# A change to a kernel

A Trainium2 kernel in raw Bass. Each change is traced through the code before it is run; then its result is given, and at the end why.

## The inputs

From the reference program:

~~~python
D_MODEL = 1024
BATCH = 1
SEQ = 256
DEPTH = 2
N_MIXERS = 2
CONV_WIDTH = 3
MLA_HEADS = 8
Q_LORA = 384
KV_LORA = 256
QK_NOPE = 128
QK_ROPE = 64
QK_HEAD = QK_NOPE + QK_ROPE
V_HEAD = 128
ROPE_THETA = 10000.0
ATTN_BLOCK = 128
PEER_HEADS = 8
PEER_KEYS = 128
PEER_EXPERTS = PEER_KEYS * PEER_KEYS
PEER_DKEY = 256
PEER_HALF = PEER_DKEY // 2
PEER_TOPK = 16
PEER_CHUNK = 128
NORM_EPS = 1e-6
kernel_name = "hybrid_shortconv_mla_peer_adaln"
_drawn_inputs = setup_inputs
def setup_inputs(seed: int = 0) -> dict:
    key = jax.random.key(seed)
    ks = jax.random.split(key, 24)
    f32 = jnp.float32
    n_conv = (DEPTH + N_MIXERS - 1) // N_MIXERS
    n_mla = DEPTH // N_MIXERS
    D = D_MODEL
    def nrm(k, shape, std):
        return jax.random.normal(k, shape, f32) * std
    def gain(k, shape):
        return 1.0 + 0.02 * jax.random.normal(k, shape, f32)
    x = jax.random.normal(ks[0], (BATCH, SEQ, D), f32)
    c = jax.random.normal(ks[1], (BATCH, D), f32)
    positions = jnp.broadcast_to(jnp.arange(SEQ, dtype=jnp.int32)[None, :], (BATCH, SEQ))
    return {
        "x": x,
        "c": c,
        "positions": positions,
        "tok_norm": gain(ks[2], (DEPTH, D)),
        "ch_norm": gain(ks[3], (DEPTH, D)),
        "ada_w": nrm(ks[4], (DEPTH, D, 6 * D), 0.5 * D ** -0.5),
        "ada_b": nrm(ks[5], (DEPTH, 6 * D), 0.02),
        "conv_in_w": nrm(ks[6], (n_conv, D, 3 * D), D ** -0.5),
        "conv_w": nrm(ks[7], (n_conv, CONV_WIDTH, D), CONV_WIDTH ** -0.5),
        "conv_out_w": nrm(ks[8], (n_conv, D, D), D ** -0.5),
        "mla_in_w": nrm(ks[9], (n_mla, D, Q_LORA + KV_LORA + QK_ROPE), D ** -0.5),
        "q_a_norm": gain(ks[10], (n_mla, Q_LORA)),
        "kv_a_norm": gain(ks[11], (n_mla, KV_LORA)),
        "q_b_w": nrm(ks[12], (n_mla, Q_LORA, MLA_HEADS * QK_HEAD), Q_LORA ** -0.5),
        "kv_b_w": nrm(ks[13], (n_mla, KV_LORA, MLA_HEADS * (QK_NOPE + V_HEAD)), KV_LORA ** -0.5),
        "q_norm": gain(ks[14], (n_mla, QK_HEAD)),
        "k_norm": gain(ks[15], (n_mla, QK_HEAD)),
        "mla_out_w": nrm(ks[16], (n_mla, MLA_HEADS * V_HEAD, D), (MLA_HEADS * V_HEAD) ** -0.5),
        "peer_q_w": nrm(ks[17], (DEPTH, D, PEER_HEADS * PEER_DKEY), D ** -0.5),
        "peer_subkeys": nrm(ks[18], (DEPTH, PEER_HEADS, 2, PEER_KEYS, PEER_HALF), PEER_HALF ** -0.5),
        "peer_u": nrm(ks[19], (DEPTH, PEER_EXPERTS, D), D ** -0.5),
        "peer_v": nrm(ks[20], (DEPTH, PEER_EXPERTS, D), 0.5),
    }
def setup_inputs(seed=0):
    import zlib
    import numpy as np
    out = dict(_drawn_inputs(seed))
    spreads = {}
    factors = {'tok_norm': 3.017,
     'ch_norm': 19.67,
     'q_a_norm': 8.0,
     'kv_a_norm': 8.0,
     'q_norm': 8.0,
     'k_norm': 8.0}
    for name, (base, spread) in spreads.items():
        noise = np.random.default_rng([zlib.crc32(name.encode()), seed]).standard_normal(out[name].shape)
        drawn = base * np.exp(spread * noise) if base else spread * noise
        out[name] = __import__('jax').numpy.asarray(drawn.astype(out[name].dtype))
    for name, factor in factors.items():
        out[name] = (out[name] * factor).astype(out[name].dtype)
    return out
~~~

## The kernel

This version passes the check below. Parts that the changes do not touch are left out, as marked.

~~~python
from contextlib import ExitStack
import numpy as np
import concourse.bass as bass
from concourse import mybir
F32 = mybir.dt.float32
F32R = mybir.dt.float32r
BF16 = mybir.dt.bfloat16
F16 = mybir.dt.float16
U32 = mybir.dt.uint32
I32 = mybir.dt.int32
ALU = mybir.AluOpType
ACT = mybir.ActivationFunctionType
AX = mybir.AxisListType
P = 128
D = 1024
KB = D // P
T = 256
TT = T // P
HEADS = 8
Q_LORA, KV_LORA, ROPE, NOPE, VH = 384, 256, 64, 128, 128
HALF_ROPE = ROPE // 2
QB, KVB = Q_LORA // P, KV_LORA // P
KEYS, TOPK = 128, 16
PAIRS = 2 * HEADS
SEL = HEADS * TOPK
EPS = 1e-6
QK_HEAD = NOPE + ROPE
RAW = 4
HI, LO = 4, 2
HI_LEAD = HI - 1
ADA = 4
ADA_FIRST = 40
QUART = KEYS // 4
AHEAD = QUART
GT = 16
DUP = 4
SEARCH = [p for h in range(0, HEADS, 2) for p in [("q", 2 * h + i) for i in range(4)] + [("u", h // 2)]]
EARLY = HEADS // 2
POOL_AHEAD = 3
TURN = (9, 13)
SCATTER = 15
FIRST = KEYS // 8
def groups_after(j):
    n = AHEAD - EARLY - SCATTER
    return range((j - SCATTER) * FIRST // n, (j - SCATTER + 1) * FIRST // n)
QUAD = 4
CANDS = 64
CAND_ROWS = ((0, 0, 1, 16), (16, 1, 3, 8), (40, 4, 4, 4), (56, 8, 8, 1))
G_SCALE = 2.0 ** 14
NEG = -3.0e38
C_ID, C_ONE, C_MASK = 0, 128, 256
C_HEAD = 640
C_GROUP = C_HEAD + 15
C_FIRST = C_GROUP + 12
C_SPREAD = C_FIRST + 8
C_FREQ = C_SPREAD + 2 * P
C_N = C_FREQ + 1
V_TOK, V_CH, V_ADAB, V_CONV, V_QA, V_KVA, V_QN, V_KN = 0, 16, 32, 128, 152, 155, 157, 160
V_N = 164
STAGES = [("conv_in", 24), ("conv_out", 8), ("sel0", 20), ("ahead0", 28), ("mix0", 192), ("last0", 32),
# ... lines 61 to 71 left out
WIDTHS = {BASE["q_b"] + _j: 2 * Q_LORA for _j in range(6)} | {BASE["k_b"] + _j: 2 * KV_LORA for _j in range(4)}
TWO_PI = 2.0 * np.pi
# ... lines 74 to 76 left out
ROUND = 12582912.0
def program(nc, xT_in, c_in, pos_in, vec_in, con_in, ada_in, pan_in, key_in, iota_in, u_in, v_in, out):
    ctx = ExitStack()
    with ctx:
        def sb(name, shape, dt=F32):
            return ctx.enter_context(nc.sbuf_tensor(name, shape, dt))
        def sem(name):
            return ctx.enter_context(nc.semaphore(name))
# ... lines 85 to 87 left out
        eps = sb("eps", [P, 1])
        crow = sb("crow", [P, D])
# ... lines 90 to 119 left out
        rms = ring_g[:, 4096:4608]
        rstd = ring_g[:, 4608:5120]
# ... lines 122 to 125 left out
        ada = arena[:, 10240:10240 + ADA * D].rearrange("p (a d) -> p a d", d=D)
        sq = arena[:, 0:2048]
# ... lines 128 to 170 left out
        banks = lambda b, n: ctx.enter_context(nc.psum_tensor(f"bank{b}", [P, n * 512], F32))
# ... lines 172 to 174 left out
        PAN = ps[0:2]
        STAT = ps[2]
        SC = ps[3:5]
        TR = ps[5:7]
        OV = ps[7]
        YB = ps[2:6]
        GB = ps[6:8]
        BC = [ps[b] for b in (0, 1, 3, 4, 5, 6)]
        silu_c = pair[:]
# ... lines 184 to 187 left out
        ident = con[:, C_ID:C_ID + P]
        ones = con[:, C_ONE:C_ONE + P]
# ... lines 190 to 196 left out
        hi_done = sem("panel_hi_ready")
        lo_done = sem("panel_lo_ready")
        pan_done = sem("panel_multiplied")
        evac = {n: sem(f"evacuated_{n}") for n, _ in STAGES}
        ada_landed = [sem(f"ada_landed{i}") for i in range(ADA)]
        ada_used = sem("ada_rows_used")
        ada1_landed = sem("ada1_landed")
        ada1_used = sem("ada1_used")
        ada_seen = sem("ada_slot_seen_free")
        s_silu = sem("silu_c_ready")
        s_c = sem("c_landed")
        rstd0 = sem("first_rstd_ready")
        by_rstd = sem("x_by_rstd_ready")
        gains0 = sem("first_gains_ready")
        by_gain = sem("x_by_gain_ready")
        x_ready = sem("x_ready")
        sq_ready = sem("squares_ready")
        sum_ready = sem("square_sums_ready")
        rms_ready = sem("rms_ready")
        sq_block = sem("block_squares_ready")
        sq_summed = sem("square_blocks_summed")
        scaled = sem("x_scaled")
        norm_hi = sem("normalised_hi_ready")
        norm_ready = sem("normalised_split")
        f32_ready = sem("activations_f32_ready")
# ... lines 222 to 272 left out
        def ring(stage, j, unroll=0, it=0):
            i = BASE[stage] + j
            step = unroll // RAW * 16
            return i % RAW, i % LO, it * step + 16 * (i // RAW + 1), it * unroll + (i + 1)
        @block.sync
        def _(sp):
            def load(src, index, stage, j, unroll=0, it=0, width=D):
                slot, _, _, n = ring(stage, j, unroll, it)
                sp.wait_ge(lo_done, n)
                sp.dma_start(raw[:, slot, 0:width], src[bass.ds(index, 1), :, 0:width].rearrange("o p n -> p (o n)")
                             ).then_inc(landed[slot], 16)
            def load_panel(stage, j, unroll=0, it=0, width=D):
                load(pan_in, it * unroll + (DENSE[stage] + j), stage, j, unroll, it, width)
            def load_ada(n, row, slot):
                sp.wait_ge(ada_used, n + 1)
                sp.dma_start(ada[:, slot, :], ada_in[bass.ds(row, 1)].rearrange("o p n -> p (o n)")
                             ).then_inc(ada_landed[slot], 16)
            def load_experts(l):
                k0 = KEYS * l
# ... lines 292 to 297 left out
                    for j in range(4):
                        load(u_in, it * 4 + (k0 + EARLY + j), f"ahead{l}", j, 4, it)
                for q in range(3):
                    with sp.Fori(0, 8) as it:
                        for e in range(4):
                            v = k0 + q * QUART + e
                            load(u_in, it * 4 + (v + AHEAD), f"mix{l}", 64 * q + 2 * e, 8, it)
                            load(v_in, it * 4 + v, f"mix{l}", 64 * q + 2 * e + 1, 8, it)
                with sp.Fori(0, 8) as it:
                    for j in range(4):
                        load(v_in, it * 4 + (k0 + 3 * QUART + j), f"last{l}", j, 4, it)
            sp.dma_start(crow[:], c_in.partition_broadcast(P)).then_inc(s_c, 16)
            for j in range(2):
                load_ada(j, KB + j, j)
            sp.dma_start(xT[:], xT_in).then_inc(s_const, 16)
            for j in range(2, ADA):
                load_ada(j, KB + j, j)
            sp.dma_start(con[:, 0:C_MASK], con_in[:, 0:C_MASK]).then_inc(s_const, 16)
            sp.dma_start(vec[:], vec_in).then_inc(s_const, 16)
            for j in range(ADA, KB):
                load_ada(j, KB + j, j % ADA)
            for j in range(2):
                load_panel("conv_in", j)
            for j in range(KB):
                load_ada(KB + j, j, j % ADA)
            for j in range(2, RAW):
                load_panel("conv_in", j)
            with sp.Fori(0, 2) as it:
                for b in range(4):
                    for j in range(3):
                        load_ada(it * 12 + (16 + 3 * b + j), it * 12 + (16 + 3 * b + j), (3 * b + j) % ADA)
                    for j in range(3):
                        load_panel("conv_in", 3 * b + j + RAW, 12, it)
            for j in range(4):
                load_panel("conv_out", RAW + j)
            sp.dma_start(keys, key_in[0]).then_inc(s_key, 16)
            load_experts(0)
            for j in range(RAW):
                load_panel("mla_in", j)
            sp.wait_ge(x_ready, 2)
            sp.dma_start(posi, pos_in.partition_broadcast(P)).then_inc(s_pos, 16)
            for j in range(RAW, 7):
                load_panel("mla_in", j)
# ... lines 341 to 356 left out
        def _(pe):
            def product(bank, slots, col0, kb, act0, acts=norm_act):
                for k in range(kb):
                    w = slice(col0 + k * P, col0 + (k + 1) * P)
                    pe.matmul(bank, w_hi[:, slots[0], w], acts[0][act0 + k], start=(k == 0), stop=False)
                    pe.matmul(bank, w_hi[:, slots[0], w], acts[1][act0 + k], start=False, stop=False)
                    last = pe.matmul(bank, w_lo[:, slots[1], w], acts[0][act0 + k], start=False, stop=(k == kb - 1))
                return last
            def wait_panel(stage, j, unroll=0, it=0):
                slots = wait_split(stage, j, unroll, it)
                pe.wait_ge(evac[stage], it * unroll + (j + 1))
                return slots
            def first_pair(hi, lo, count, slots, acts=norm_act):
                for half, p in [(half, p) for half in range(2) for p in range(2)]:
                    s = slots[p]
                    for k in range(half * KB // 2, (half + 1) * KB // 2):
                        if p == 0:
                            pe.wait_ge(hi, count + k + 1)
                        w = slice(k * P, (k + 1) * P)
                        pe.matmul(PAN[p][:, 0:T], w_hi[:, s[0], w], acts[0][k], start=(k == 0), stop=False)
                        pe.matmul(PAN[p][:, 0:T], w_lo[:, s[1], w], acts[0][k], start=False, stop=False)
                for p, s in enumerate(slots):
                    for k in range(KB):
                        if p == 0:
                            pe.wait_ge(lo, count + k + 1)
                        w = slice(k * P, (k + 1) * P)
                        mm = pe.matmul(PAN[p][:, 0:T], w_hi[:, s[0], w], acts[1][k], start=False, stop=(k == KB - 1))
                    mm.then_inc(pan_done, 1)
            def full_panel(stage, j, unroll=0, it=0, acts=norm_act):
                slots = wait_panel(stage, j, unroll, it)
                product(PAN[j % 2][:, 0:T], slots, 0, KB, 0, acts).then_inc(pan_done, 1)
            def square_sums(n):
                for t in range(TT):
                    pe.wait_ge(sq_ready, n - 1 + t + 1)
                    for k in range(KB):
                        mm = pe.matmul(STAT[:, t * P:(t + 1) * P], ones, sq[:, t * D + k * P:t * D + (k + 1) * P],
                                       start=(k == 0), stop=(k == KB - 1))
                mm.then_inc(sum_ready, 1)
            def block_square_sum(n):
                pe.wait_ge(sq_summed, n // 2)
                pe.matmul(STAT[:, 0:T], ones, sq_sum, start=True, stop=False)
                pe.wait_ge(sq_block, KB * n // 2)
                pe.matmul(STAT[:, 0:T], ones, sq[:, (KB - 1) * T:KB * T], start=False, stop=True).then_inc(sum_ready, 1)
            def wait_split(stage, j, unroll, it):
                slot, lo_slot, _, n = ring(stage, j, unroll, it)
                pe.wait_ge(lo_done, n + RAW)
                return slot, lo_slot
            def wait_u(l, stage, j, unroll, it, nth):
                slots = wait_split(stage, j, unroll, it)
                pe.wait_ge(pan_read[l], nth)
                return slots
            def u_panel(l, stage, j, unroll, it, nth, bank):
                product(bank[:, 0:T], wait_u(l, stage, j, unroll, it, nth), 0, KB, 0).then_inc(pan_done, 1)
            def v_panel(stage, j, unroll, it, par, e):
                slots = wait_split(stage, j, unroll, it)
                for t in range(TT):
                    a = slice(e * T + t * P, e * T + (t + 1) * P)
                    for wt, parts in ((wt_hi, (0, 1)), (wt_lo, (0,))):
                        for v in parts:
                            for n in range(2):
                                mm = pe.matmul(YB[2 * t + n][:], wt[:, par, a], (w_hi, w_lo)[v][:, slots[v], n * 512:(n + 1) * 512],
                                               start=False, stop=False, skip_group_check=True)
                mm.then_inc(pan_done, 1)
            def scatter_side(l, par, count):
                pe.wait_ge(hot_ready, count)
                pe.wait_ge(g_read, count + 1)
                hb = hot_b[:, par, :].rearrange("p (t b) -> p t b", t=GT)
                hg = hot_g[:, par, :].rearrange("p (t a) -> p t a", t=GT)
                for t in range(GT):
                    o = t % (GT // 2) * 2 * QUART
                    mm = pe.matmul(GB[t // (GT // 2)][:, o:o + 2 * QUART], hb[:, t, :], hg[:, t, :], start=True,
                                   stop=True)
                mm.then_inc(g_done, 1)
            def scatter(l, par, count):
                pe.wait_ge(hot_ready, count)
                pe.wait_ge(g_read, count)
                hb = hot_b[:, par, :].rearrange("p (t b) -> p t b", t=GT)
                hg = hot_g[:, par, :].rearrange("p (t x a) -> p t x a", x=2, t=GT)
                for t in range(GT):
                    for x in range(2):
                        mm = pe.matmul(GB[par][:, t * QUART:(t + 1) * QUART], hb[:, t, :], hg[:, t, x, :],
                                       start=(x == 0), stop=(x == 1))
                mm.then_inc(g_done, 1)
# ... lines 440 to 442 left out
                def scores(i, h, p):
                    pe.wait_ge(pan_read[l], i + 3)
                    pe.wait_ge(sc_used, 16 * l + 2 * h + p + 1)
                    for t in range(TT):
                        mm = pe.matmul(SC[p][:, t * P:(t + 1) * P], q_sb[:, p, t * P:(t + 1) * P],
                                       keys[:, (2 * h + p) * KEYS:(2 * h + p + 1) * KEYS], start=True, stop=True)
                    mm.then_inc(sc_done, 1)
# ... lines 450 to 456 left out
                def turn(t):
                    pe.wait_ge(dec_done, TT * l + t + 1)
                    for n, src in enumerate((eab[:, (2 * t) * SEL:(2 * t + 1) * SEL],
                                             eab[:, (2 * t + 1) * SEL:(2 * t + 2) * SEL], gate[:, t, :])):
                        mm = pe.transpose(GB[t][:, n * P:(n + 1) * P], src, ident)
                    mm.then_inc(idx_done, 1)
# ... lines 463 to 494 left out
            def latent_sums(bank, n, k0, blocks):
                pe.wait_ge(lat_sq, n)
                for k in range(blocks):
                    mm = pe.matmul(bank[:, 0:T], ones, sqn[:, (k0 + k) * T:(k0 + k + 1) * T],
                                   start=(k == 0), stop=(k == blocks - 1))
                mm.then_inc(lat_sum, 1)
            def head_sums(bank, n, nope, rope):
                pe.wait_ge(head_sq, n)
                for h in range(HEADS):
                    pe.matmul(bank[0:HEADS, 0:T], con[:, C_HEAD + 7 - h:C_HEAD + 15 - h], nope[:, h * T:(h + 1) * T],
                              start=(h == 0), stop=False)
                for i, (src, c) in enumerate(rope):
                    mm = pe.matmul(bank[0:HEADS, 0:T], con[:, c:c + HEADS], src, start=False,
                                   stop=(i == len(rope) - 1))
                mm.then_inc(head_sum, 1)
            def attention():
# ... lines 511 to 533 left out
                for n, bank in enumerate((SC[0], SC[1], TR[0], TR[1])):
                    for k in range(KVB):
# ... lines 536 to 539 left out
                        mm = pe.matmul(bank[:], act_hi[:, a], w_lo[:, lo_slots[k], w], start=False, stop=(k == KVB - 1))
                mm.then_inc(pan_done, 2)
                head_sums(STAT, 2, sqk, [(sqkr[:, x * T:(x + 1) * T], C_FIRST) for x in range(2)])
                for i in range(10):
# ... lines 544 to 551 left out
                    for e in range(2):
# ... lines 553 to 557 left out
                        mm = pe.matmul(BC[i % len(BC)][:, e * T:(e + 1) * T], w, r, start=True, stop=True)
                    mm.then_inc(bc_done, 1)
                pe.wait_ge(qz_ready, 1)
                pe.wait_ge(qk_ready, 1)
                for i in range(HEADS + 3):
                    if i < HEADS:
# ... lines 564 to 566 left out
                        for t, (c0, c1) in enumerate(((0, P), (P, 3 * P))):
# ... lines 568 to 570 left out
                            for x in range(2):
                                z0 = (2 * h + x) * T + t * P
                                k0 = (2 * x + h // 4) * T
                                mm = pe.matmul(o, qz[:, z0:z0 + P], rot[:, k0:k0 + n], start=False, stop=(x == 1))
                        mm.then_inc(s_done, 1)
                    if 2 <= i <= HEADS + 1:
                        h = i - 2
# ... lines 578 to 580 left out
                        for b in range(3):
                            mm = pe.transpose(TR[h % 2][:, b * P:(b + 1) * P], s_sb[:, h % 3, b * P:(b + 1) * P], ident)
                        mm.then_inc(p_tr, 1)
                    if i >= 3:
                        h = i - 3
# ... lines 586 to 589 left out
                        v0, v1 = vv[:, h * VH:(h + 1) * VH], vv[:, D + h * VH:D + (h + 1) * VH]
                        pe.matmul(o[:, 0:P], v0, pT[:, h % 2, 0:P], start=True, stop=True)
                        pe.matmul(o[:, P:2 * P], v0, pT[:, h % 2, P:2 * P], start=True, stop=False)
                        pe.matmul(o[:, P:2 * P], v1, pT[:, h % 2, 2 * P:3 * P], start=False, stop=True
                                  ).then_inc(o_done, 1)
                pe.wait_ge(o_copied, HEADS)
                with pe.Fori(0, 2) as it:
                    for j in range(4):
                        full_panel("mla_out", j, 4, it)
            pe.sem_inc(pan_done, HI)
            pe.sem_inc(g_done, 2)
            pe.wait_ge(s_const, 48)
            square_sums(1)
            first_pair(norm_hi, norm_ready, 0, [wait_panel("conv_in", p) for p in range(2)])
            for j in range(2, 24):
                full_panel("conv_in", j)
            first_pair(conv_hi, conv_split, 0, [wait_panel("conv_out", p) for p in range(2)], conv_act)
            for j in range(2, 8):
                full_panel("conv_out", j, acts=conv_act)
            peer(0)
            attention()
            peer(1)
        @block.scalar
        def _(act):
            def split_hi(stage, j, unroll=0, it=0):
                slot, _, count, n = ring(stage, j, unroll, it)
                width = D if unroll else WIDTHS.get(BASE[stage] + j, D)
                act.wait_ge(landed[slot], count)
                act.wait_ge(pan_done, n)
                nc.scalar.copy(w_hi[:, slot, 0:width], raw[:, slot, 0:width]).then_inc(hi_done, 1)
            def split_act(n, c0, width):
                act.wait_ge(f32_ready, n)
                nc.scalar.copy(act_hi[:, c0:c0 + width], lat[:, c0:c0 + width]).then_inc(act_hi_ready, 1)
            def warm(func):
                nc.scalar.activation(warm_to[:], eps[:], func)
            def squares(t):
                by_block = lambda a, w: a.rearrange("p (k t) -> p k t", t=w)
                nc.scalar.activation(by_block(sq[:, t * D:(t + 1) * D], P), by_block(xT[:], T)[:, :, t * P:(t + 1) * P],
                                     ACT.Square).then_inc(sq_ready, 1)
            def rms_of(n):
                act.wait_ge(sum_ready, n)
                nc.scalar.activation(rms[:, 0:T], STAT[:, 0:T], ACT.Sqrt, bias=eps[:], scale=1.0 / D
                                     ).then_inc(rms_ready, 1)
            def normalise(n, l, s0):
                for k in range(KB):
                    act.wait_ge(scaled, KB * (n - 1) + k + 1)
                    c = l * 48 + s0 * KB + k
                    nc.scalar.activation(act_hi[:, k * T:(k + 1) * T], act32[:, k * T:(k + 1) * T],
                                         ACT.Identity, bias=mod[:, c:c + 1]).then_inc(norm_hi, 1)
            def conv_high(k):
                act.wait_ge(conv_gated, k + 1 if k < KB // 2 else KB)
                if k >= KB // 2 + 2:
                    act.wait_ge(conv_split, k - 1)
                nc.scalar.copy(conv_act[0][k], conv_ps[k]).then_inc(conv_hi, 1)
            def residual_panels(stage, after):
                warm(ACT.Sqrt)
                for i in range(KB):
                    act.wait_ge(evac[stage], i + 3)
                    c = slice(i * T, (i + 1) * T)
                    nc.scalar.activation(sq[:, c], xT[:, c], ACT.Square).then_inc(sq_block, 1)
                    split_hi(*((stage, i + HI_LEAD) if i + HI_LEAD < KB else (after, i + HI_LEAD - KB)))
            def gelu(l, stage, j, unroll, it, bank, slot):
                act.wait_ge(pan_done, ring(stage, j, unroll, it)[3] + HI)
                nc.scalar.activation(ring_g[:, bass.ds(slot * T, T)], bank[:, 0:T], ACT.Gelu).then_inc(pan_read[l], 1)
            def copy_gates(quarter, par, count, token0):
                act.wait_ge(g_done, count + 2)
                g = arena[:, quarter % 2 * QUART * T:(quarter % 2 + 1) * QUART * T].rearrange("p (a t) -> p a t", t=T)
                nc.scalar.copy(g[:, :, bass.ds(token0, GT)], GB[par][:].rearrange("p (t a) -> p a t", a=QUART)
                               ).then_inc(g_read, 1)
            def copy_first(quarter, count, token0):
                act.wait_ge(g_done, count + 2)
                g = arena[:, quarter % 2 * QUART * T:(quarter % 2 + 1) * QUART * T].rearrange("p (a t) -> p a t", t=T)
                for n in range(2):
                    i = nc.scalar.copy(g[:, :, bass.ds(token0 + n * (GT // 2), GT // 2)],
                                       GB[n][:].rearrange("p (t x a) -> p x a t", x=2, a=QUART)[:, 0])
                i.then_inc(g_first, 1)
            def split_weighted(par, count):
                act.wait_ge(w_mul, count)
                nc.scalar.copy(wt_hi[:, par, :], w32[:]).then_inc(wt_hi_ready, 1)
            def peer(l):
                rms_of(2 * l + 2)
# ... lines 671 to 673 left out
                for i, (kind, n) in enumerate(SEARCH):
                    split_hi(f"sel{l}", i + HI_LEAD)
                    if kind == "q":
                        act.wait_ge(pan_done, ring(f"sel{l}", i)[3] + HI)
                        nc.scalar.copy(q_sb[:, n % 2, :], PAN[i % 2][:, 0:T]).then_inc(pan_read[l], 1)
                    else:
                        gelu(l, f"sel{l}", i, 0, 0, PAN[i % 2], n)
                def turned(t):
                    act.wait_ge(idx_done, TT * l + t + 1)
                    nc.scalar.mul(g32_t[:, t * P:(t + 1) * P], GB[t][:, 2 * P:3 * P], G_SCALE
                                  ).then_inc(gate_copied, 1)
                    for n, to in enumerate((ia_t, ib_t)):
                        i = nc.scalar.copy(to[:, t * P * DUP:(t + 1) * P * DUP].rearrange("p (t r) -> p t r", r=DUP),
                                           GB[t][:, n * P:(n + 1) * P].unsqueeze(2).broadcast_to([P, P, DUP]))
                    i.then_inc(idx_copied, 1)
# ... lines 689 to 712 left out
                def last_body(it, end):
                    for s in range(2):
                        if not (end and s and l):
                            split_hi(f"last{l}", 2 * s + HI_LEAD, 4, it)
                        if not (end and s):
                            split_weighted(1 - s, it * 2 + (64 * l + 48 + s + 2))
                        if not (end and l):
                            split_hi(f"last{l}", 2 * s + 1 + HI_LEAD, 4, it)
                with act.Fori(0, 7) as it:
                    last_body(it, False)
                last_body(7, True)
                act.wait_ge(pan_done, ring(f"last{l}", 31)[3] + HI)
                for n in range(2):
                    i = nc.scalar.mul(yrow[:, n * 512:(n + 1) * 512], YB[n][:], 1.0 / G_SCALE)
                i.then_inc(y0_copied, 1)
                if l == 0:
                    warm(ACT.Sqrt)
                    for t in range(TT):
                        act.wait_ge(yt_added, 2 * t + 2)
                        squares(t)
            act.sem_inc(g_read, 2)
            act.wait_ge(s_c, 16)
            nc.scalar.activation(crow[:], crow[:], ACT.Silu).then_inc(s_silu, 1)
            act.wait_ge(s_silu, 1)
            nc.scalar.copy(silu_c, crow[:]).then_inc(s_silu, 1)
            act.wait_ge(s_const, 48)
            for t in range(TT):
                squares(t)
            act.wait_ge(s_eps, 1)
            warm(ACT.Sqrt)
            rms_of(1)
            for j in range(2):
                split_hi("conv_in", j)
            act.wait_ge(by_rstd, 1)
            act.wait_ge(gains0, 1)
            for k in range(KB):
                c = slice(k * T, (k + 1) * T)
                nc.scalar.activation(act32[:, c], act32[:, c], ACT.Copy, scale=gain[:, k:k + 1]).then_inc(by_gain, 1)
            act.wait_ge(by_gain, KB)
            normalise(1, 0, 0)
            split_hi("conv_in", 2)
            for it in range(2):
                for b in range(4):
                    for j in range(3):
                        split_hi("conv_in", 12 * it + 3 * b + j + HI_LEAD)
                    if it == 0:
                        conv_high(b)
            act.wait_ge(pan_done, ring("conv_in", 23)[3] + HI)
            for k in range(KB // 2, KB):
                conv_high(k)
# ... lines 763 to 799 left out
            for i, bank in enumerate((OV, STAT)):
                act.wait_ge(head_sum, i + 1)
                nc.scalar.activation(rms[0:HEADS, i * T:(i + 1) * T], bank[0:HEADS, 0:T], ACT.Sqrt,
                                     bias=eps[0:HEADS], scale=1.0 / QK_HEAD).then_inc(head_rms, 1)
            warm(ACT.Exp)
            split_hi("v_b", 1 + HI_LEAD)
# ... lines 806 to 812 left out
            for i in range(HEADS + 3):
                if 2 <= i <= HEADS + 1:
                    act.wait_ge(p_tr, i - 1)
                    nc.scalar.copy(pT[:, i % 2, :], TR[i % 2][:, 0:384]).then_inc(p_copied, 1)
                if i < HEADS:
                    act.wait_ge(s_masked, i + 1)
# ... lines 819 to 823 left out
                if i >= 3:
                    h = i - 3
                    act.wait_ge(o_done, h + 1)
                    nc.scalar.copy(act_hi[:, h * T:(h + 1) * T], (OV, STAT)[h % 2][:, 0:T]).then_inc(o_hi, 1)
            residual_panels("mla_out", "sel1")
            peer(1)
        @block.gpsimd
        def _(pool):
            def split_lo(stage, j, unroll=0, it=0):
                slot, lo_slot, _, n = ring(stage, j, unroll, it)
                width = D if unroll else WIDTHS.get(BASE[stage] + j, D)
                pool.wait_ge(hi_done, n)
                pool.wait_ge(pan_done, n + HI - LO)
                pool.tensor_tensor(w_lo[:, lo_slot, 0:width], raw[:, slot, 0:width],
                                   w_hi[:, slot, 0:width].bitcast(F32), ALU.subtract).then_inc(lo_done, 1)
            def select_panels(l):
                with pool.Fori(0, 5) as it:
                    for j in range(4):
                        split_lo(f"sel{l}", j, 4, it)
                for j in range(POOL_AHEAD):
                    split_lo(f"ahead{l}", j)
            split_lo("conv_in", 0)
            pool.wait_ge(s_const, 48)
            pool.wait_ge(rstd0, 1)
            pool.tensor_tensor(act32.rearrange("p (k t) -> p k t", t=T), xT[:].rearrange("p (k t) -> p k t", t=T),
                               rstd[:, 0:T].unsqueeze(1).broadcast_to([P, KB, T]), ALU.mult).then_inc(by_rstd, 1)
            for j in range(1, 24):
                split_lo("conv_in", j)
            with pool.Fori(0, 2) as it:
                for j in range(4):
                    split_lo("conv_out", j, 4, it)
            select_panels(0)
            with pool.Fori(0, 96 - ADA_FIRST) as it:
                pool.wait_ge(ada1_used, it + 1)
                pool.sem_inc(ada_seen, 1)
                pool.dma_start(ada1[:], ada_in[bass.ds(it + ADA_FIRST, 1)].rearrange("o p n -> p (o n)")
                               ).then_inc(ada1_landed, 16)
            pool.wait_ge(lo_done, ring("mla_in", 0)[3] + RAW)
            for j in range(1, 7):
                split_lo("mla_in", j)
# ... lines 864 to 871 left out
        def _(dve):
            def split_lo(stage, j, unroll=0, it=0):
                slot, lo_slot, _, n = ring(stage, j, unroll, it)
                width = D if unroll else WIDTHS.get(BASE[stage] + j, D)
                dve.wait_ge(hi_done, n)
                dve.wait_ge(pan_done, n + HI - LO)
                dve.tensor_tensor(w_lo[:, lo_slot, 0:width], raw[:, slot, 0:width], w_hi[:, slot, 0:width].bitcast(F32),
                                  ALU.subtract).then_inc(lo_done, 1)
            def split_act(n, c0, width):
                dve.wait_ge(act_hi_ready, n)
                dve.tensor_tensor(act_lo[:, c0:c0 + width], lat[:, c0:c0 + width],
                                  act_hi[:, c0:c0 + width].bitcast(F32), ALU.subtract).then_inc(act_ready, 1)
            def wait_product(stage, j, unroll=0, it=0):
                dve.wait_ge(pan_done, ring(stage, j, unroll, it)[3] + HI)
            def mod_col(l, s):
                return l * 48 + s * KB
            def modulation(col, n, sums=ada_sum):
                dve.drain()
                dve.tensor_tensor(mod[:, bass.ds(col, n)], sums[:, 0:n], vec[:, bass.ds(col + V_ADAB, n)], ALU.add)
                dve.drain()
            def ada_row(row, step, it, j, by=silu_c):
                slot = row % ADA
                dve.wait_ge(ada_landed[slot], it * (step // ADA * 16) + 16 * (row // ADA + 1))
                dve.tensor_tensor_reduce(out=ada[:, slot, :], in0=ada[:, slot, :], in1=by, scale=1.0,
                                         scalar=0.0, op0=ALU.mult, op1=ALU.add, accum_out=conv_sum[:, j:j + 1]
                                         ).then_inc(ada_used, 1)
            def ada1_row(n, j):
                dve.wait_ge(ada1_landed, n * 16 + 16)
                dve.tensor_tensor_reduce(out=ada1[:], in0=ada1[:], in1=crow[:], scale=1.0, scalar=0.0, op0=ALU.mult,
                                         op1=ALU.add, accum_out=ada_sum[:, j:j + 1]).then_inc(ada1_used, 1)
            def inverse_rms(n):
                dve.wait_ge(rms_ready, n)
                dve.reciprocal(rstd[:, 0:T], rms[:, 0:T])
            def gains(l, g0, s0):
                sc = mod_col(l, s0 + 1)
                dve.scalar_tensor_tensor(out=gain[:], in0=mod[:, sc:sc + KB], scalar=1.0, in1=vec[:, g0:g0 + KB],
                                         op0=ALU.add, op1=ALU.mult)
                dve.drain()
            def scale_x(release=True):
                dve.drain()
                for k in range(KB):
                    c = slice(k * T, (k + 1) * T)
                    i = dve.scalar_tensor_tensor(out=act32[:, c], in0=xT[:, c], scalar=gain[:, k:k + 1],
                                                 in1=rstd[:, 0:T], op0=ALU.mult, op1=ALU.mult)
                    if release:
                        i.then_inc(scaled, 1)
            def normalised_lo(n, l, s0):
                sh = mod_col(l, s0)
                for k in range(KB):
                    dve.wait_ge(norm_hi, KB * (n - 1) + k + 1)
                    c = slice(k * T, (k + 1) * T)
                    dve.scalar_tensor_tensor(out=act_lo[:, c], in0=act32[:, c], scalar=mod[:, sh + k:sh + k + 1],
                                             in1=act_hi[:, c].bitcast(F32), op0=ALU.add, op1=ALU.subtract
                                             ).then_inc(norm_ready, 1)
            def add_to_x(stage, l, last_count):
                dve.drain()
                dve.sem_inc(evac[stage], 2)
                for j in range(KB):
                    wait_product(stage, j)
                    xk = xT[:, j * T:(j + 1) * T]
                    dve.scalar_tensor_tensor(out=xk, in0=PAN[j % 2][:, 0:T], scalar=mod[:, mod_col(l, 2) + j:mod_col(l, 2) + j + 1],
                                             in1=xk, op0=ALU.mult, op1=ALU.add).then_inc(evac[stage], 1)
                    if j < KB - 1:
                        dve.drain()
# ... lines 936 to 944 left out
            def best_first(sets, release=0):
                for src, vals, _, _ in sets:
                    dve.max(vals[:, 0:8], src)
                dve.drain()
                for src, vals, idx, _ in sets:
                    dve.max_index(idx[:, 0:8], vals[:, 0:8], src)
                for i, (src, vals, _, spare) in enumerate(sets):
                    r = dve.match_replace(spare, vals[:, 0:8], src, NEG)
                    if i % TT == TT - 1 and i < release * TT:
                        r.then_inc(sc_used, 1)
                dve.drain()
            def best_second(sets):
                for _, vals, _, spare in sets:
                    dve.max(vals[:, 8:16], spare)
                dve.drain()
                for _, vals, idx, spare in sets:
                    dve.max_index(idx[:, 8:16], vals[:, 8:16], spare)
                dve.drain()
# ... lines 963 to 966 left out
                def halves(h):
                    return [(SC[p][:, t * P:(t + 1) * P], tops[:, t, p, :],
                             top_i[:, t, (p * HEADS + h) * TOPK:(p * HEADS + h + 1) * TOPK],
                             work[:, (2 * p + t) * P:(2 * p + t + 1) * P]) for p in range(2) for t in tiles]
                def pairs(h):
                    return [(cands[:, t, :], best_v[:, t, h * TOPK:(h + 1) * TOPK],
                             best_p[:, t, h * TOPK:(h + 1) * TOPK], cwork[:, t * CANDS:(t + 1) * CANDS]) for t in tiles]
                def add_halves():
                    for c0, i0, rows, width in CAND_ROWS:
                        dve.tensor_tensor(cands[:, :, c0:c0 + rows * width].rearrange("p t (i j) -> p t i j", j=width),
                                          tops[:, :, 0, i0:i0 + rows].unsqueeze(3).broadcast_to([P, TT, rows, width]),
                                          tops[:, :, 1, 0:width].unsqueeze(2).broadcast_to([P, TT, rows, width]), ALU.add)
                    dve.drain()
# ... lines 980 to 990 left out
                def next_lo():
                    split_lo(f"ahead{l}", next(lows))
# ... lines 993 to 1074 left out
            def second_key_hots(par, count, token0):
                dve.wait_ge(g_done, count)
                dve.tensor_tensor(wide(hot_b[:, par, :]), each(ib_t, KEYS, token0), numbers(0, KEYS), ALU.is_equal)
            def first_key_hots(quarter, par, token0):
                dve.tensor_tensor(wide(hot_a[:, par, :]), each(ia_t, QUART, token0),
                                  numbers(quarter * QUART, QUART), ALU.is_equal)
                dve.drain()
                for x, g in enumerate((gh_t, gl_t)):
                    part = hot_g[:, par, :].rearrange("p (t x a r) -> p t x a r", t=GT, x=2, r=DUP)[:, :, x]
                    i = dve.tensor_tensor(part, wide(hot_a[:, par, :]), each(g, QUART, token0), ALU.mult)
                i.then_inc(hot_ready, 1)
            def add_gates(quarter, nth, token0):
                dve.wait_ge(g_first, nth)
                g = arena[:, quarter % 2 * QUART * T:(quarter % 2 + 1) * QUART * T].rearrange("p (a t) -> p a t", t=T)
                for n in range(2):
                    two = GB[n][:].rearrange("p (t x a) -> p x a t", x=2, a=QUART)
                    to = g[:, :, bass.ds(token0 + n * (GT // 2), GT // 2)]
                    i = dve.tensor_tensor(to, two[:, 1], to, ALU.add)
                i.then_inc(g_read, 1)
            def weigh(slot, key, count):
                dve.drain()
                dve.wait_ge(g_read, count)
                dve.tensor_tensor(w32[:], ring_g[:, bass.ds(slot * T, 2 * T)], arena[:, bass.ds(key * T, 2 * T)],
                                  ALU.mult).then_inc(w_mul, 1)
            def split_weighted(par, count):
                dve.wait_ge(wt_hi_ready, count)
                dve.tensor_tensor(wt_lo[:, par, :], w32[:], wt_hi[:, par, :].bitcast(F32), ALU.subtract
                                  ).then_inc(wt_ready, 1)
# ... lines 1103 to 1134 left out
                def last_body(it, end):
                    for s in range(2):
                        split_lo(f"last{l}", 2 * s + 1, 4, it)
                        if not (end and s):
                            weigh(it * 4 + (2 * s + 2), it * 4 + (QUART + 2 * s + 2), 64 * l + 64 + 2)
                        if not (end and s and l):
                            split_lo(f"last{l}", 2 * s + 2, 4, it)
                        if not (end and s):
                            split_weighted(1 - s, it * 2 + (64 * l + 48 + s + 2))
                    if l == 0:
                        ada1_row(it + 48, 0)
                        modulation(it + (ADA_FIRST + 48), 1)
# ... lines 1147 to 1165 left out
            def peer(l):
                gains(l, V_CH + l * KB, 3)
                inverse_rms(2 * l + 2)
                scale_x()
                normalised_lo(2 * l + 2, l, 3)
                select(l)
                experts(l)
# ... lines 1173 to 1200 left out
            def attention():
# ... lines 1202 to 1214 left out
                def latents(n, k0, blocks):
                    r = rstd[:, (n - 1) * T:n * T]
                    dve.wait_ge(lat_rms, n)
                    dve.reciprocal(r, rms[:, (n - 1) * T:n * T])
                    dve.drain()
                    for k in range(k0, k0 + blocks):
                        lk = lat[:, k * T:(k + 1) * T]
                        dve.scalar_tensor_tensor(out=lk, in0=lk, scalar=vec[:, V_QA + k:V_QA + k + 1], in1=r,
                                                 op0=ALU.mult, op1=ALU.mult)
                    dve.drain()
                    dve.sem_inc(f32_ready, 1)
# ... lines 1226 to 1247 left out
                dve.wait_ge(head_rms, 1)
                dve.reciprocal(rstd[0:HEADS, 0:T], rms[0:HEADS, 0:T]).then_inc(head_rstd, 1)
                wait_product("v_b", 1)
                for n, bank in enumerate((SC[0], SC[1], TR[0], TR[1])):
# ... lines 1252 to 1271 left out
                dve.wait_ge(head_rms, 2)
                dve.reciprocal(rstd[0:HEADS, T:2 * T], rms[0:HEADS, T:2 * T]).then_inc(head_rstd, 1)
                dve.drain()
                dve.wait_ge(trig, 1)
# ... lines 1276 to 1310 left out
                                          ALU.subtract).then_inc(o_copied, 1)
                add_to_x("mla_out", 1, 3)
            dve.memset(eps[:], EPS)
            dve.memset(zero[:].bitcast(F32), 0.0)
            dve.memset(u_pad[:, 0:2], 0.0).then_inc(s_eps, 1)
            dve.sem_inc(lo_done, RAW)
            dve.sem_inc(ada_used, ADA)
            dve.sem_inc(ada1_used, 1)
            dve.sem_inc(sc_used, 2)
            dve.sem_inc(evac["conv_in"], 2)
            dve.wait_ge(s_silu, 1)
            for j in range(KB):
                ada_row(j, 0, 0, j, crow[:])
                if j == 5:
                    dve.wait_ge(rms_ready, 1)
                    dve.reciprocal(rstd[:, 0:T], rms[:, 0:T]).then_inc(rstd0, 1)
            dve.wait_ge(s_const, 48)
            modulation(KB, KB, conv_sum)
            gains(0, V_TOK, 0)
            dve.sem_inc(gains0, 1)
            dve.wait_ge(s_silu, 2)
            for half in range(2):
                for j in range(4):
                    ada_row(KB + 4 * half + j, 0, 0, j)
                modulation(4 * half, 4, conv_sum)
                dve.sem_inc(scaled, 4)
            normalised_lo(1, 0, 0)
            def conv_low(k):
                dve.wait_ge(conv_hi, k + 1)
                dve.tensor_tensor(conv_act[1][k], conv_ps[k], conv_act[0][k].bitcast(F32), ALU.subtract
                                  ).then_inc(conv_split, 1)
            for it in range(2):
                for b in range(4):
                    if b:
                        ada_row(15 + 3 * b, 12, it, 3 * b - 1)
                    wait_product("conv_in", 12 * it + 3 * b)
                    dve.tensor_copy(c_sb, PAN[3 * b % 2][:, 0:T]).then_inc(evac["conv_in"], 1)
                    ada_row(16 + 3 * b, 12, it, 3 * b)
                    dve.drain()
                    wait_product("conv_in", 12 * it + 3 * b + 1)
                    dve.tensor_tensor(u_pad[:, 2:2 + T], PAN[(3 * b + 1) % 2][:, 0:T], c_sb, ALU.mult
                                      ).then_inc(evac["conv_in"], 1)
                    dve.drain()
                    tap = lambda i: vec[:, it * 4 + V_CONV + i * KB + b:it * 4 + V_CONV + i * KB + b + 1]
# ... lines 1355 to 1362 left out
                    dve.drain()
                    wait_product("conv_in", 12 * it + 3 * b + 2)
                    dve.tensor_tensor(conv_ps[4 * it + b], PAN[(3 * b + 2) % 2][:, 0:T], conv_t, ALU.mult
                                      ).then_inc(evac["conv_in"], 1)
                    dve.drain()
                    dve.sem_inc(conv_gated, 1)
# ... lines 1369 to 1378 left out
def shape_constants():
# ... lines 1380 to 1392 left out
    con[:, C_FREQ] = np.tile(freq.astype(np.float32), 4)
    return con
def kernel(x, c, positions, tok_norm, ch_norm, ada_w, ada_b, conv_in_w, conv_w, conv_out_w,
# ... lines 1396 to 1399 left out
    def cols(v):
        return np.ascontiguousarray(v).reshape(-1, P).T
    def panels(w):
        k, n = w.shape[0] // P, w.shape[1] // P
        return w.reshape(k, P, n, P).transpose(2, 1, 0, 3).reshape(n, P, k * P)
    def packed(p, per):
        n, _, w = p.shape
        out = np.zeros((n // per, P, D), p.dtype)
        out[:, :, 0:per * w] = p.reshape(n // per, per, P, w).transpose(0, 2, 1, 3).reshape(n // per, P, per * w)
        return out
# ... lines 1410 to 1415 left out
    conv_in = np.stack([ci[KB:2 * KB], ci[2 * KB:3 * KB], ci[0:KB]], 1).reshape(3 * KB, P, D)
    lora = Q_LORA + KV_LORA
    rope_in = [np.tile(mla_in_w[0][:, lora + h * HALF_ROPE:lora + (h + 1) * HALF_ROPE], (1, 4)) for h in range(2)]
# ... lines 1419 to 1427 left out
    ropes = lambda v: [np.tile(v[NOPE + h * HALF_ROPE:NOPE + (h + 1) * HALF_ROPE], 4)[:, None] for h in range(2)]
# ... lines 1429 to 1447 left out
    ins = [nc.dram_tensor("in_" + n, a.shape, mybir.dt.from_np(a.dtype), kind="ExternalInput").ap() for n, a in arrays.items()]
    out = nc.dram_tensor("out", (P, KB * T), F32, kind="ExternalOutput").ap()
# ... lines 1450 to 1453 left out
~~~

## The check

Each version is built for the chip and then run in the instruction-level simulator with its race detector on. The run must end, and the outputs must be finite and agree with the reference within bounds. A version can fail by a data race, a semaphore race, a deadlock, NaN or inf, wrong values, a read of memory that it has not written, or a refusal by the build. The simulator fills memory that was never written with NaN and refuses most reads of bytes that still belong to an earlier tile.

## Change 1, to the kernel above

~~~diff
--- before.py
+++ after.py
@@ -28,7 +28,7 @@
 RAW = 4
 HI, LO = 4, 2
 HI_LEAD = HI - 1
-ADA = 4
+ADA = 6
 ADA_FIRST = 40
 QUART = KEYS // 4
 AHEAD = QUART
@@ -206,6 +206,8 @@
         s_silu = sem("silu_c_ready")
         s_c = sem("c_landed")
         rstd0 = sem("first_rstd_ready")
+        rstd0_spread = sem("first_rstd_spread")
+        rstd0_copied = sem("first_rstd_of_all_tokens_ready")
         by_rstd = sem("x_by_rstd_ready")
         gains0 = sem("first_gains_ready")
         by_gain = sem("x_by_gain_ready")
@@ -307,25 +309,22 @@
                     for j in range(4):
                         load(v_in, it * 4 + (k0 + 3 * QUART + j), f"last{l}", j, 4, it)
             sp.dma_start(crow[:], c_in.partition_broadcast(P)).then_inc(s_c, 16)
-            for j in range(2):
-                load_ada(j, KB + j, j)
+            load_ada(0, KB, 0)
             sp.dma_start(xT[:], xT_in).then_inc(s_const, 16)
-            for j in range(2, ADA):
-                load_ada(j, KB + j, j)
             sp.dma_start(con[:, 0:C_MASK], con_in[:, 0:C_MASK]).then_inc(s_const, 16)
             sp.dma_start(vec[:], vec_in).then_inc(s_const, 16)
-            for j in range(ADA, KB):
+            for j in range(1, KB):
                 load_ada(j, KB + j, j % ADA)
             for j in range(2):
                 load_panel("conv_in", j)
             for j in range(KB):
-                load_ada(KB + j, j, j % ADA)
+                load_ada(KB + j, j, (KB + j) % ADA)
             for j in range(2, RAW):
                 load_panel("conv_in", j)
             with sp.Fori(0, 2) as it:
                 for b in range(4):
                     for j in range(3):
-                        load_ada(it * 12 + (16 + 3 * b + j), it * 12 + (16 + 3 * b + j), (3 * b + j) % ADA)
+                        load_ada(it * 12 + (16 + 3 * b + j), it * 12 + (16 + 3 * b + j), (16 + 3 * b + j) % ADA)
                     for j in range(3):
                         load_panel("conv_in", 3 * b + j + RAW, 12, it)
             for j in range(4):
@@ -599,7 +598,17 @@
             pe.sem_inc(pan_done, HI)
             pe.sem_inc(g_done, 2)
             pe.wait_ge(s_const, 48)
-            square_sums(1)
+            for t in range(TT):
+                pe.wait_ge(sq_ready, t + 1)
+                for k in range(KB):
+                    mm = pe.matmul(STAT[:, t:t + 1], sq[:, t * D + k * P:t * D + (k + 1) * P], ones[:, 0:1],
+                                   start=(k == 0), stop=(k == KB - 1))
+            mm.then_inc(sum_ready, 1)
+            pe.wait_ge(rstd0, 1)
+            for t in range(TT):
+                mm = pe.matmul(STAT[:, T + t * P:T + (t + 1) * P], rstd[:, t:t + 1].broadcast_to([P, P]), ident,
+                               start=True, stop=True)
+            mm.then_inc(rstd0_spread, 1)
             first_pair(norm_hi, norm_ready, 0, [wait_panel("conv_in", p) for p in range(2)])
             for j in range(2, 24):
                 full_panel("conv_in", j)
@@ -732,15 +741,19 @@
                         squares(t)
             act.sem_inc(g_read, 2)
             act.wait_ge(s_c, 16)
-            nc.scalar.activation(crow[:], crow[:], ACT.Silu).then_inc(s_silu, 1)
+            nc.scalar.activation(silu_c, crow[:], ACT.Silu).then_inc(s_silu, 1)
             act.wait_ge(s_silu, 1)
-            nc.scalar.copy(silu_c, crow[:]).then_inc(s_silu, 1)
+            nc.scalar.copy(crow[:], silu_c).then_inc(s_silu, 1)
             act.wait_ge(s_const, 48)
             for t in range(TT):
                 squares(t)
             act.wait_ge(s_eps, 1)
             warm(ACT.Sqrt)
-            rms_of(1)
+            act.wait_ge(sum_ready, 1)
+            nc.scalar.activation(rms[:, 0:TT], STAT[:, 0:TT], ACT.Sqrt, bias=eps[:], scale=1.0 / D
+                                 ).then_inc(rms_ready, 1)
+            act.wait_ge(rstd0_spread, 1)
+            nc.scalar.copy(rstd[:, T:2 * T], STAT[:, T:2 * T]).then_inc(rstd0_copied, 1)
             for j in range(2):
                 split_hi("conv_in", j)
             act.wait_ge(by_rstd, 1)
@@ -842,12 +855,11 @@
                         split_lo(f"sel{l}", j, 4, it)
                 for j in range(POOL_AHEAD):
                     split_lo(f"ahead{l}", j)
-            split_lo("conv_in", 0)
             pool.wait_ge(s_const, 48)
-            pool.wait_ge(rstd0, 1)
+            pool.wait_ge(rstd0_copied, 1)
             pool.tensor_tensor(act32.rearrange("p (k t) -> p k t", t=T), xT[:].rearrange("p (k t) -> p k t", t=T),
-                               rstd[:, 0:T].unsqueeze(1).broadcast_to([P, KB, T]), ALU.mult).then_inc(by_rstd, 1)
-            for j in range(1, 24):
+                               rstd[:, T:2 * T].unsqueeze(1).broadcast_to([P, KB, T]), ALU.mult).then_inc(by_rstd, 1)
+            for j in range(24):
                 split_lo("conv_in", j)
             with pool.Fori(0, 2) as it:
                 for j in range(4):
@@ -889,10 +901,10 @@
                 dve.drain()
                 dve.tensor_tensor(mod[:, bass.ds(col, n)], sums[:, 0:n], vec[:, bass.ds(col + V_ADAB, n)], ALU.add)
                 dve.drain()
-            def ada_row(row, step, it, j, by=silu_c):
+            def ada_row(row, step, it, j):
                 slot = row % ADA
                 dve.wait_ge(ada_landed[slot], it * (step // ADA * 16) + 16 * (row // ADA + 1))
-                dve.tensor_tensor_reduce(out=ada[:, slot, :], in0=ada[:, slot, :], in1=by, scale=1.0,
+                dve.tensor_tensor_reduce(out=ada[:, slot, :], in0=ada[:, slot, :], in1=silu_c, scale=1.0,
                                          scalar=0.0, op0=ALU.mult, op1=ALU.add, accum_out=conv_sum[:, j:j + 1]
                                          ).then_inc(ada_used, 1)
             def ada1_row(n, j):
@@ -1320,10 +1332,10 @@
             dve.sem_inc(evac["conv_in"], 2)
             dve.wait_ge(s_silu, 1)
             for j in range(KB):
-                ada_row(j, 0, 0, j, crow[:])
+                ada_row(j, 0, 0, j)
                 if j == 5:
                     dve.wait_ge(rms_ready, 1)
-                    dve.reciprocal(rstd[:, 0:T], rms[:, 0:T]).then_inc(rstd0, 1)
+                    dve.reciprocal(rstd[:, 0:TT], rms[:, 0:TT]).then_inc(rstd0, 1)
             dve.wait_ge(s_const, 48)
             modulation(KB, KB, conv_sum)
             gains(0, V_TOK, 0)
~~~

### Trace

1. Hunks in order.
- `ADA = 6`: the width of `ada`, the number of `ada_landed` semaphores, the slot arithmetic and the initial `ada_used`.
- Two new semaphores, `rstd0_spread` and `rstd0_copied`.
- SP: ADA row 0 goes first, then `xT`, `con` and `vec`, then rows 1..7; slots become `row % ADA`.
- PE: square sums become columns `STAT[:, 0:2]`, and a spread into `STAT[:, 256:512]` is added.
- ACT: Silu writes `silu_c`, a copy then goes to `crow`; a two-column Sqrt; a copy from STAT to `rstd[:, T:2T]`.
- Pool: waits `rstd0_copied`, reads `rstd[:, T:2T]`; `split_lo("conv_in", 0)` comes later.
- DVE: `ada_row` always reads `silu_c`; the reciprocal covers two columns.

2. Ring of six. `load_ada(n)` waits `ada_used >= n + 1`, and DVE starts it at 6.
- n=0..5 pass at once. n=6 needs 7, so row 0 is consumed, and row 0 owned slot 0. n=15 (slot 3) needs 16, so row 9 (slot 3) is consumed.
- Row 16 is in slot 4; the DVE wait is `16 * (16 // 6 + 1)` = 48, and rows 4, 10, 16 put 48 there.
- In trip it=1, row 28 is also in slot 4. The step adds `12 // 6 * 16` = 32, giving 80; rows 4, 10, 16, 22, 28 give 80.
- The last row, 39, is in slot 3: 16+3*3+2=27, 16*(4+1)+32=112; rows 3, 9, 15, 21, 27, 33, 39 make seven, 112. The counts agree.

3. Does the wider `ada` overrun? It ends at 10240+6*1024=16384. `copy_first` uses `arena` up to 2*32*256=16384, so the extent exists. Names that may lie in 14336..16384 are in left-out lines; nothing printed claims those columns during the ADA rows.

4. Can the new SP order hang? Loads 6 and 7 need rows 0 and 1 consumed, which need `s_silu` 1 and `crow`, both fed earlier on SP. DVE stops after row 5 for `rms_ready`; that chain needs `s_const` 48, and its three DMAs precede row 1. Panel 4 needs `lo_done >= 5`, thus Pool's first split, which now follows `by_rstd`. The chain `rms_ready` → `rstd0` → spread → copy → Pool contains no wait on panel 4. Loads 14 and 15 need rows 8 and 9; those follow `gains0` and `s_silu` 2 with no panel in between. No cycle.

5. Do the column sums compute the same thing? `sq[:, t*D+k*P ...]` is stationary with 128 features by 128 tokens; `ones[:, 0:1]` is moving. Output partition m is the sum for token t*128+m, over eight k. The t=0 group has stopped before t=1's `start` clears the bank's bits, so its finished data stays. Sqrt with `scale=1.0 / D` and bias `eps` on [128, 2] is the former formula.

6. Spread: the stationary is `rstd[:, t:t+1]` broadcast to [128, 128], the moving operand is `ident`. out[m, n] = rstd of token n of half t. Columns T+t*P end at 512, within the bank. PE waits `rstd0`, which follows DVE's reciprocal, which follows ACT's read of `STAT[:, 0:2]` through `rms_ready`; so PE's second use of the bank is ordered after ACT's read. ACT waits `rstd0_spread`, incremented by the last matmul, and matmuls complete in order. Pool waits the copy's own increment. `rstd` is 512 columns, so T:2T fits. Nothing is open there.

7. `crow` and `silu_c`. Silu reads `crow`, writes `silu_c`, increments to 1. ACT waits 1, then `nc.scalar.copy(crow[:], silu_c)` increments to 2. The overwrite of `crow` follows the read. DVE waits `s_silu` 1 before row 0, so the values of `silu_c` exist. By bytes, both later accesses are reads.

8. Which memory is `silu_c`? It is `pair[:]`, defined just after the PSUM names. `banks = lambda b, n: ... psum_tensor(..., [P, n * 512], F32)` takes a bank count n, and `D` = 1024 is two banks of 512. The definition line itself is left out, but the printed lambda and the name make a two-bank PSUM tensor by far the likeliest reading. One PSUM input to `tensor_tensor_reduce` is legal, since `ada` is in SBUF.

9. Question: who touches those two banks between `s_silu` 1 and 2? ACT reads `silu_c` in the copy to `crow`. DVE passes `dve.wait_ge(s_silu, 1)` and runs `ada_row(0, 0, 0, 0)` with `in1=silu_c`. Its other wait is `ada_landed[0] >= 16`, from the DMA right behind `crow`'s, which does not depend on ACT's copy. Nothing in rows 0..7 waits `s_silu` 2; that wait stands only after `gains0`.
Before the change DVE read `crow` in SBUF here, while ACT wrote `silu_c`, so the engines did not meet in the banks of `silu_c`. The change turns this into ACT and DVE both reading the same banks and partitions, unordered. The Trainium skill's PSUM page says that two engines in one bank and quadrant at once raise a collision, reads against reads included, with wrong data read.

10. How likely is the overlap? Both engines leave on the same semaphore value. Row 0's DMA is issued directly behind `crow`'s, while Silu must still run after `s_c`, with its table load; the row has probably landed by then. The copy and the reduce each stream 1024 elements in the same order. Overlap is probable, and in any case nothing orders them.

11. Does the kernel treat such pairs as hazards elsewhere? `conv_high` makes ACT wait `conv_split >= k - 1` for k >= 6, though ACT and DVE only read `conv_ps` there. This would fit the bank rule; the layout is in left-out lines, so it proves nothing.

12. Remaining: Pool's `split_lo` 0 in the loop waits `hi_done` 1 and `pan_done` 3, the latter met by the initial 4. `ada1_row` reads `crow` long after `s_silu` 2. `sum_ready` and `rms_ready` still get one increment each, so later n counts hold.

13. Weighing: ring, arithmetic and ordering of the norm path close. The open fault is step 9, an unordered ACT and DVE access to the PSUM banks of `silu_c`, met at ADA row 0. It rests on `pair` being PSUM and on the detector counting two reads of one bank as a conflict. The forecast is a data race of the bank-conflict kind; failing that, a pass, with the widened `ada` as the next risk.

Verdict before the run: it fails with a data race (chance of passing: 41 in 100).

### Result

The version failed with a data race.

~~~text
PsumBankConflict: PSUM bank conflict (core 0): DVE READ(bank5) and the earlier Activation READ(bank5) both use PSUM bank 5, partitions 0-31, and nothing orders them: the earlier instruction is Activation instruction #2 and engine DVE is only synchronized with Activation instructions through #1.
Prior Instruction I-8277 : ACT TensorCopy wait:S[silu_c_ready]>=1 out=[dt.float32@crow_set:[[1024, 128], [1, 1024]]] in=[dt.float32@bank5_set:[[1024, 128], [1, 1024]]]  update:S[silu_c_ready]++1
Current Instruction I-10580 : DVE TENSOR_TENSOR_REDUCE wait:S[ada_landed0]>=16 out=[dt.float32@arena_set+10240:[[16384, 128], [1, 1024]], dt.float32@bank7_set+258:[[512, 128], [1, 1]]] in=[dt.float32@arena_set+10240:[[16384, 128], [1, 1024]], dt.float32@bank5_set:[[1024, 128], [1, 1024]], 0, 1] isa_opcode=174 verify=True op_name=TENSOR_TENSOR_REDUCE rd1_en=True subdim=0 shape=CustomDveShape.TTSS imm2=0.0 row=1 perf_max=0 stateful=False 
~~~

## Trying a fix

Step 9 found it. The message's Activation instruction #2 is the copy from `silu_c` to `crow`; the DVE instruction is row 0's reduce, both reading bank 5. `dve.wait_ge(s_silu, 1)` orders DVE only through Activation's #1, so it must wait for count 2.

~~~diff
--- before.py
+++ after.py
@@ -1331,5 +1331,5 @@
             dve.sem_inc(sc_used, 2)
             dve.sem_inc(evac["conv_in"], 2)
-            dve.wait_ge(s_silu, 1)
+            dve.wait_ge(s_silu, 2)
             for j in range(KB):
                 ada_row(j, 0, 0, j)
~~~

Count 2 comes from the copy itself, so every DVE read of `silu_c` follows ACT's last printed read of it. The copy waits only for Silu, so no cycle appears, and the later wait for 2 is already met. The remaining risks are names in left-out lines within arena columns 14336 to 16384, and the broadcast stationary operand of the spread, both hidden until now. A pass is more likely than not. Chance of passing: 75 in 100.

The patched version passed the check.

The pass confirms that ordering row 0 after the copy removes the conflict, and with it that the six-slot ring and the spread meet the check; the patched version was not run on a chip. The patch cures the fault: DVE now starts its reads of `silu_c` after ACT's copy has completed. It gives up the overlap of row 0 with that copy and keeps every hunk of the change.

## Why change 1 failed

The rule that decides the case is the one in the message: two engines that access one bank and quadrant with nothing ordering them conflict, reads against reads included; the Trainium skill's PSUM page says the same of accesses at the same time.

Before the change, rows 0 to 7 read `crow` in SBUF, and `silu_c` was read only after `dve.wait_ge(s_silu, 2)`, so ACT's access to the banks was over.

On a chip an overlap is likely and not run here; the page measured an error status and mostly wrong data for the colliding readers.

The trace in hindsight. The forecast was right. Step 9 decided it, with the same pair, the same missing wait and the read-read rule. The recounts in steps 2 and 3 hold: 48 and 80 for slot 4, 112 for row 39, and 16384 for the end of `ada`, which the message's row length for `arena` also shows. Step 8 rested on the left-out definition of `pair` and on the `banks` lambda; `bank5_set` with 1024 columns settles it, as the message settles step 13's doubt about read pairs. Step 3 leaned on left-out names in `arena`; the patched version keeps the six-row ring and passes, which settles that for the check. Step 11's reading of `conv_ps` stays unproved.

To carry over. When a change moves an operand from SBUF to a PSUM tensor, list every access of the other engines to those banks in the same quadrants, reads too, and check that a semaphore wait orders each of them before or after the moved access. Here the value waited for had to count ACT's copy, and 1 did not.
